# A change to a kernel

A Trainium2 kernel in Tile for eight cores. Each change is traced through the code before it is run; then its result is given, and at the end why.

## The inputs

From the reference program:

~~~python
D_MODEL = 1024
BATCH = 1
SEQ = 1024
DEPTH = 1
HEAD_DIM = 64
ROPE_THETA = 10000.0
EPS = 1e-6
ATTN_SCALE = HEAD_DIM ** -0.5
Q_BLOCK = 128
DSA_HEADS = 8
DSA_Q_RANK = 256
DSA_KV_RANK = 128
IDX_HEADS = 8
IDX_DIM = 64
IDX_SCALE = IDX_HEADS ** -0.5 * IDX_DIM ** -0.5
DSA_TOPK_MAX = 256
NSA_HEADS = 8
NSA_KV_HEADS = 2
NSA_GROUP = NSA_HEADS // NSA_KV_HEADS
CMP_BLOCK = 32
CMP_STRIDE = 16
SLC_BLOCK = 64
SLC_COUNT = 16
WINDOW = 512
FORCE_BONUS = 1e4
MIX_WIDTH = DSA_HEADS * HEAD_DIM + NSA_HEADS * HEAD_DIM
IN_SIZES = (DSA_Q_RANK, DSA_KV_RANK, IDX_DIM, IDX_HEADS,
            NSA_HEADS * HEAD_DIM, 3 * 2 * NSA_KV_HEADS * HEAD_DIM, NSA_HEADS * 3)
IN_WIDTH = sum(IN_SIZES)
MEM_LEN = 256
XATTN_HEADS = 4
XATTN_HEAD_DIM = 128
D_FF = 4 * D_MODEL
kernel_name = "hybrid_dsa_nsa_memory_block"
~~~

The reference program's inputs, by name, type and shape, before any split over the cores:

~~~text
x: bfloat16 [1, 1024, 1024]
mem: bfloat16 [1, 256, 1024]
norm1_g: bfloat16 [1, 1024]
w_in: bfloat16 [1, 1024, 1760]
dsa_cq_g: bfloat16 [1, 256]
dsa_ckv_g: bfloat16 [1, 128]
w_dsa_uq: bfloat16 [1, 256, 512]
w_dsa_ukv: bfloat16 [1, 128, 128]
w_idx_q: bfloat16 [1, 256, 512]
idx_k_ln_g: bfloat16 [1, 64]
idx_k_ln_b: bfloat16 [1, 64]
dsa_qn_g: bfloat16 [1, 64]
dsa_kn_g: bfloat16 [1, 64]
nsa_cmp_pe: bfloat16 [1, 2, 32, 64]
w_nsa_cmp: bfloat16 [1, 2, 32, 64, 64]
nsa_qn_g: bfloat16 [1, 64]
nsa_kn_g: bfloat16 [1, 3, 64]
w_out: bfloat16 [1, 1024, 1024]
norm2_g: bfloat16 [1, 1024]
mem_norm_g: bfloat16 [1, 1024]
w_xq: bfloat16 [1, 1024, 512]
w_xk: bfloat16 [1, 1024, 512]
w_xv: bfloat16 [1, 1024, 512]
xq_norm_g: bfloat16 [1, 128]
xk_norm_g: bfloat16 [1, 128]
w_xo: bfloat16 [1, 512, 1024]
norm3_g: bfloat16 [1, 1024]
w_ff_in: bfloat16 [1, 1024, 4096]
w_ff_out: bfloat16 [1, 4096, 1024]
~~~

## The kernel

This version passes the check below. Parts that the changes do not touch are left out, as marked.

~~~python
import numpy as np
import concourse.bass as bass
import concourse.tile as tile
from concourse import mybir
F32 = mybir.dt.float32
F16 = mybir.dt.float16
BF16 = mybir.dt.bfloat16
ALU = mybir.AluOpType
ACT = mybir.ActivationFunctionType
AX = mybir.AxisListType
NEG = -1.0e30
EPS = 1e-6
NITER = 12
NWARM = 8
ALLC = [list(range(8))]
def input_shard_spec():
    return {
        "mem": (None, "hbm", None),
        "w_xk": (None, None, ("core_a", "core_b")),
        "w_xv": (None, None, ("core_a", "core_b")),
    }
def _bf16(a):
    import ml_dtypes
    return np.ascontiguousarray(a, dtype=np.float32).astype(ml_dtypes.bfloat16)
def _tables():
    inv = (10000.0 ** (-np.arange(32) / 32)).astype(np.float32)
    def cs(pos):
        ang = pos.astype(np.float32)[:, None] * inv[None]
        c, s = np.cos(ang), np.sin(ang)
        return np.concatenate([c, c, -s, s], -1).astype(np.float32)
    i = np.arange(128)
    rope = np.stack([cs(8 * i + c) for c in range(8)])
    ropec = np.zeros((128, 128), np.float32)
    ropec[:63] = cs(np.arange(63) * 16 + 31)
    hh, ii = i // 16, i % 16
    rk, ik = i // 16, i % 16
    dm = np.zeros((8, 128, 128), np.float32)
    wm = np.zeros((8, 128, 128), np.float32)
    cm = np.zeros((8, 128, 8, 63), np.float32)
    fm = np.zeros((8, 128, 8, 128), np.float32)
    n = np.arange(63)
    for c in range(8):
        valid = (ik[None] < ii[:, None]) | ((ik[None] == ii[:, None]) & (rk[None] <= c))
        dm[c] = np.where(valid, 0, NEG)
        wm[c] = np.where(valid, NEG, 0)
        for ib in range(8):
            t = 128 * ib + 8 * ii + c
            cm[c, :, ib] = np.where(16 * n[None] + 31 <= t[:, None], 0, NEG)
        tk = 128 * np.arange(8)[:, None] + (8 * ik + rk)[None]
        fm[c] = np.where(tk[None] <= (8 * i + c)[:, None, None], 0, NEG)
    core = np.concatenate([dm, wm, cm.reshape(8, 128, 504), fm.reshape(8, 128, 1024)], -1)
    rep = np.zeros((128, 8, 8, 16), np.float32)
    rept = np.zeros((128, 8, 128), np.float32)
    for ib in range(8):
        for q in range(16):
            rep[16 * ib + q, ib, :, q] = 1
        rept[i, ib, 16 * ib + ii] = 1
    hm = (hh[:, None] == np.arange(8)[None]).astype(np.float32)
    shared = np.concatenate([rep.reshape(128, 1024), rept.reshape(128, 1024), np.eye(128, dtype=np.float32), hm], -1)
    sharedf = np.concatenate([np.eye(128, dtype=np.float32), ropec, np.broadcast_to(255.0 - np.arange(9, dtype=np.float32), (128, 9))], -1)
    return rope, _bf16(core), _bf16(shared), sharedf
def kernel(tc, ins, outs):
    nc = tc.nc
# ... lines 64 to 67 left out
    shared_d = nc.inline_tensor(shared_np, name="tb_shared")
    ones_d = nc.inline_tensor(np.ones((1, 4096), np.float16), name="tb_ones")
    sharedf_d = nc.inline_tensor(sharedf_np, name="tb_sharedf")
    V, S, G, T, Y = nc.vector, nc.scalar, nc.gpsimd, nc.tensor, nc.sync
# ... lines 72 to 75 left out
    with tc.sbuf_pool(name="pp", bufs=1) as pp, tc.psum_pool(name="ps", bufs=1) as ps:
        cnt = [0]
        def P(shape, dt, name, pool=pp, tag=None, bufs=1):
            cnt[0] += 1
            return pool.tile(shape, dt, name=f"{name}_{cnt[0]}", tag=tag or f"{name}_{cnt[0]}", bufs=bufs)
        def PS(n, dt=F32, tag="a", bufs=2):
            cnt[0] += 1
            return ps.tile([128, n], dt, name=f"ps{tag}_{cnt[0]}", tag=f"ps{tag}", bufs=bufs)
        def row_bc(dst, ap1d, n, eng):
            eng.dma_start(out=dst, in_=ap1d.rearrange("(o n) -> o n", o=1).broadcast_to([128, n]))
# ... lines 86 to 90 left out
        idb = P([128, 128], BF16, "idb")
        idf = sharedf[:, 0:128]
        ropec = sharedf[:, 128:256]
# ... lines 94 to 97 left out
        id16 = P([128, 128], F16, "id16")
        onesb = P([128, 128], BF16, "onesb")
        MKV = P([128, 8, 256], F16, "MKV")
        xg = P([128, 2, 128], BF16, "xg")
        epsc = P([128, 1], F32, "epsc")
        V.memset(epsc[:], EPS)
        def rstd_of(ss, n, dim, pool, name, parts=128, newton=False):
            r = P([128, n], F32, name + "r", pool)
            if not newton:
                S.activation(r[0:parts], ss, ACT.Ln, scale=1.0 / dim, bias=epsc[0:parts])
                S.activation(r[0:parts], r[0:parts], ACT.Exp, scale=-0.5)
                return r
            a = P([128, n], F32, name + "a", pool)
            V.tensor_scalar(a[:], ss, 1.0 / dim, EPS, op0=ALU.mult, op1=ALU.add)
            l = P([128, n], F32, name + "l", pool)
            S.activation(l[:], a[:], ACT.Ln)
            S.activation(r[:], l[:], ACT.Exp, scale=-0.5)
            y2 = P([128, n], F32, name + "y2", pool)
            V.tensor_tensor(y2[:], r[:], r[:], op=ALU.mult)
            V.tensor_tensor(y2[:], y2[:], a[:], op=ALU.mult)
            V.tensor_scalar(y2[:], y2[:], -0.5, 1.5, op0=ALU.mult, op1=ALU.add)
            V.tensor_tensor(r[:], r[:], y2[:], op=ALU.mult)
            return r
        pb_cm = tc.sbuf_pool(name="pb", bufs=1)
        pb = pb_cm.__enter__()
        pa_cm = tc.sbuf_pool(name="pa", bufs=1, side="right", reuse_waits="tile")
        ap = pa_cm.__enter__()
        w_in = P([128, 8, 1760], BF16, "w_in", ap, tag="win")
        core = P([128, 1784], BF16, "core", pb)
        rope = P([128, 128], F32, "rope", pb)
        g1 = P([128, 1024], BF16, "g1", ap)
        Y.dma_start(out=x_sb[:], in_=x_d.rearrange("(i c) d -> i c d", c=8)[:, bass.ds(pid, 1), :].rearrange("i c d -> i (c d)"))
        row_bc(g1[:], w["norm1_g"], 1024, S)
        S.dma_start(out=idb[:], in_=shared_d[:, 2048:2176])
        def w_in_load(a, b):
            Y.dma_start(out=w_in[:, :, a:b], in_=w["w_in"][:, a:b].rearrange("(k p) n -> p k n", p=128))
# ... lines 134 to 144 left out
        hg = P([128, 8, 64], BF16, "hg", pb)
        def gld(slot, ap1d, n=64):
            row_bc(hg[:, slot:slot + n // 64, :].rearrange("p a b -> p (a b)"), ap1d, n, G)
# ... lines 148 to 161 left out
        for dup in range(2):
            for kv in range(2 - dup):
                Y.dma_start(out=wcmp[64 * dup:64 * dup + 64, kv],
                            in_=w["w_nsa_cmp"][kv].rearrange("(j c) d e -> c d j e", c=8)[bass.ds(pid, 1)].rearrange("c d j e -> (c d) j e"))
        pe_r = P([8, 64], BF16, "pe_r", ap)
        Y.dma_start(out=pe_r[:], in_=w["nsa_cmp_pe"].rearrange("a (j c) d -> c (a j) d", c=8)[bass.ds(pid, 1)].rearrange("c a d -> (c a) d"))
        m8 = P([128, 4096], BF16, "m8", tag="wxA")
        mem, gm = m8[:, 0:1024], m8[:, 1024:2048]
        wxkv = m8[:, 2048:4096].rearrange("p (k n) -> p k n", k=8)
        dm, wm = core[:, 0:128], core[:, 128:256]
        fmm = core[:, 760:1784]
        ms_cm = tc.manual_schedule(engines={mybir.EngineType.PE, mybir.EngineType.DVE, mybir.EngineType.Activation, mybir.EngineType.Pool})
        ms_cm.__enter__()
        V.memset(onesb[:], 1.0)
        V.memset(x1[:, 0:512], 0.0)
        warm = PS(512, F32, "p", 4)
        wsrc = x1[:, 0:256].bitcast(BF16)
        for _ in range(NWARM):
            T.matmul(warm[:], onesb[:], wsrc, start=True, stop=True)
        V.tensor_copy(id16[:], idb[:])
        vrow = P([128, 5, 65], F16, "vrow", ap)
        G.memset(vrow[:], 1.0)
        ones1 = P([1, 64], F32, "ones1", ap)
        G.memset(ones1[:], 1.0)
        vc = P([64, 2, 65], F16, "vc", pb)
        G.memset(vc[:], 1.0)
        tpos = P([128, 8, 8, 16], F16, "tpos", pb, tag="tpos")
        hgs = P([128, 2, 64], F32, "hgs", pb)
        K2 = P([128, 2, 1024], F16, "K2", pb)
        Q2 = P([128, 8, 128], F16, "Q2", pb)
        G.memset(Q2[0:64, :, 64:128], 0.0)
        G.memset(Q2[64:128, :, 0:64], 0.0)
        xg32 = P([128, 1024], F32, "xg32", pb, tag="rl", bufs=2)
        xhr = P([128, 1024], BF16, "xhr", ap, tag="r2a")
# ... lines 196 to 201 left out
        def x_tr(i, row, hf):
            xtp[i, hf] = PS(512, BF16, "a")
            for k in range(4):
                kk = 4 * hf + k
                T.transpose(xtp[i, hf][:, k * 128:(k + 1) * 128], row[:, kk * 128:(kk + 1) * 128], idb[:])
            S.copy(xT[i][:, 4 * hf:4 * hf + 4, :].rearrange("p a b -> p (a b)"), xtp[i, hf][:])
# ... lines 208 to 218 left out
        def proj_mm(ci, hls=(0, 1), ks=range(8)):
            a, b = chunks[ci]
            for hl in hls:
                for k in ks:
                    T.matmul(pj[ci][:, 0:b - a], xT[hl][:, k, :], w_in[:, k, a:b], start=(k == 0 and hl == 0), stop=(k == 7 and hl == 1))
        def proj_evac(ci, act):
            a, b = chunks[ci]
            if act:
                S.activation(proj[:, a:b], pj[ci][:, 0:b - a], ACT.Copy, scale=rs1[:, 0:1])
            else:
                V.tensor_scalar(proj[:, a:b], pj[ci][:, 0:b - a], rs1[:, 0:1], None, op0=ALU.mult)
        kvn = proj[:, 968:1736].rearrange("p (b k g d) -> p b k g d", b=3, k=2, g=2)
        def rope_apply(dst, src, n, eng, table, parts=128, mid=None):
            c2 = table[0:parts, 0:64].unsqueeze(1).broadcast_to([parts, n, 64])
            en = "g" if eng is G else "v"
            t1, t2 = [P([128, n, 64], F32, f"rp{i}", ap, tag=f"rp{i}{en}_{n}") for i in (1, 2)]
            eng.tensor_tensor(t1[0:parts], src, c2, op=ALU.mult)
            if mid:
                mid()
            for half in range(2):
                s = table[0:parts, 64 + 32 * half:96 + 32 * half].unsqueeze(1).broadcast_to([parts, n, 32])
                eng.tensor_tensor(t2[0:parts, :, 32 * half:32 * half + 32], src[:, :, 32 - 32 * half:64 - 32 * half], s, op=ALU.mult)
            eng.tensor_tensor(dst, t1[0:parts], t2[0:parts], op=ALU.add)
        khl = P([128, 9, 2, 64], F16, "khl", ap)
        ktl = P([128, 10, 128], F16, "ktl", ap)
        KI = P([128, 8, 128], F16, "KI", ap)
        KR = P([128, 8, 5, 128], F16, "KR", ap)
        VG = P([128, 8, 5, 65], F16, "VG", pb)
        CP = P([128, 8, 256], F32, "CP", tag="wxB")
        KB = P([128, 5, 8, 8, 16], F16, "KB", pb)
        KBv = KB[:].rearrange("p s k r q -> p s (k r q)")
        KIv = P([128, 8, 8, 16], F16, "KIv", pb, tag="KIv")
        cgm = tc.collective(replica_groups=ALLC, shared_outs=[KI[:], KR[:], CP[0:63], VG[:]], sems=4)
        cg_ = cgm.__enter__()
        s0, s1, s2, s3 = cg_.sems
        st = P([128, 2], F32, "st", ap)
        j2 = P([128, 256], F32, "j2", ap)
        j3 = P([128, 128], F32, "j3", ap)
        mu = P([128, 1], F32, "mu", ap)
# ... lines 258 to 319 left out
        qsq1 = P([128, 8, 64], F32, "qsq1", pb, tag="KIv")
# ... lines 321 to 326 left out
        def q_proj(j):
            qp = PS(512, F32, "p", 4)
            n_ = 0
            for t in (cch, ccl):
                for k in range(2):
                    T.matmul(qp[:], t[:, k, :], w_uq[:, k, j * 512:(j + 1) * 512], start=(n_ == 0), stop=(n_ == 3))
                    n_ += 1
            return qp[:].rearrange("p (h d) -> p h d", h=8)
        def q_hilo(j, src, eng, hicopy):
            rope_apply(qr_[j], src, 8, eng, rope)
            hicopy(qh_[j][0], qr_[j].unsqueeze(2).broadcast_to([128, 8, 2, 64]))
            eng.tensor_tensor(qh_[j][1], qr_[j], qh_[j][0][:, :, 0], op=ALU.subtract)
# ... lines 339 to 378 left out
        i0 = cg_.remote_dma_broadcast_einops(KI[:], ktl[:, 5, :], remote_sem=s0, repeat="R p f -> S p R f")
        cg_.wait_inc(s0, i0, acquire=[KI[:]])
        for t in (m8[0:1, 0:1], m8[0:1, 1024:1025], m8[0:1, 2048:2049], xg[0:1, 0, 0:1], core[0:1, 0:1], gB[0:1, 0, 0:1]):
            G.memset(t, 0.0)
# ... lines 383 to 387 left out
        row_bc(xg[:, 0, :], w["xq_norm_g"], 128, Y)
        Y.dma_start(out=core[:], in_=core_d[bass.ds(pid, 1), :, :].rearrange("o p f -> (o p) f"))
        row_bc(gB[:, 0, :], w["norm2_g"], 1024, Y)
        row_bc(gB[:, 1, :], w["norm3_g"], 1024, Y)
        pep = PS(1024, BF16, "a")
        peT = P([64, 8], BF16, "peT", ap)
        T.transpose(pep[0:64, 0:8], pe_r[:], idb[0:8, 0:8])
        S.copy(peT[:], pep[0:64, 0:8])
        S.copy(kvs[:], kvp[:, 0:128])
        kx = kvn[:, 1:3, 0]
        kss = P([128, 5], F32, "kss", ap)
        kh4 = kh[:, 0:4].rearrange("p (a b) d -> p a b d", a=2)
        S.activation(khs[:, 0:4].rearrange("p (a b) d -> p a b d", a=2), kx, ACT.Square)
        S.activation(khs[:, 4], kvs[:, 0:64], ACT.Square)
        q_tr(0, [S.copy, V.tensor_copy], "a", 2)
        cst = PS(512, F32, "p", 4)
        for kv in range(2):
            for j in range(4):
                T.matmul(cst[0:1, kv * 64:(kv + 1) * 64], peT[:, kv * 4 + j:kv * 4 + j + 1], wcmp[0:64, kv, j, :], start=(j == 0), stop=(j == 3))
        csb = P([1, 2, 2, 64], F32, "csb", ap)
        S.copy(csb[:], cst[0:1, 0:128].rearrange("p (k d) -> p k d", k=2).unsqueeze(2).broadcast_to([1, 2, 2, 64]))
        G.tensor_tensor(selw, rept, wq[:].unsqueeze(2).broadcast_to([128, 8, 128]), op=ALU.mult)
        V.tensor_reduce(kss[:], khs, axis=AX.X, op=ALU.add)
        proj_mm(3, (1,))
        V.tensor_copy(KIv[:], KI[:].rearrange("p r (k q) -> p k r q", k=8))
        KIf = KIv[:].rearrange("p k r q -> p (k r q)")
        rk = rstd_of(kss[:], 5, 64, ap, "rk")
        proj_evac(3, True)
        rls = {}
        def ix_qk(bs, rl=None):
            sp = PS(512, F32, "p", 4) if rl is not None else PS(1024, F32, "a")
            if rl is None:
                rl = P([128, 2, 1024], F16, "rl", pb, tag="rl", bufs=2)
            o = 0
            for b in bs:
                nk = 128 * (b + 1)
                for c0 in range(0, nk, 512):
                    c1 = min(nk, c0 + 512)
                    st_ = (o + c0) % 512 == 0
                    T.matmul(sp[:, o + c0:o + c1], qT[0][0][:, b, :], KIf[:, c0:c1], start=st_, stop=False, skip_group_check=True)
                    T.matmul(sp[:, o + c0:o + c1], qT[0][1][0:64, b, :], KIf[0:64, c0:c1], start=False, stop=True, skip_group_check=True)
                rls[b] = (rl, o)
                o += nk
            S.activation(rl[:, 0, 0:o], sp[:, 0:o], ACT.Relu)
            return lambda: V.scalar_tensor_tensor(rl[:, 1, 0:o], sp[:, 0:o], 0.0, rl[:, 0, 0:o], op0=ALU.max, op1=ALU.subtract)
        def ix_sum(b):
            nk = 128 * (b + 1)
            rl, o = rls[b]
            for hl in range(2):
                for c0 in range(0, nk, 512):
                    c1 = min(nk, c0 + 512)
                    T.matmul(scp[c0 // 512][:, 0:c1 - c0], selw[:, b, :], rl[:, hl, o + c0:o + c1], start=(b == 7 and hl == 0), stop=(b == c0 // 128 and hl == 1), skip_group_check=True)
        scp = [PS(512, F32, "p", 4) for _ in range(2)]
        V.tensor_tensor(kh4, kx, rk[:, 0:4].rearrange("p (a b) -> p a b", a=2).unsqueeze(3).broadcast_to([128, 2, 2, 64]), op=ALU.mult)
        V.scalar_tensor_tensor(kh[:, 4], kvs[:, 0:64], rk[:, 4:5], hg[:, 3, :], op0=ALU.mult, op1=ALU.mult)
        V.tensor_tensor(kh4, kh4, hg[:, 1:3, :].unsqueeze(2).broadcast_to([128, 2, 2, 64]), op=ALU.mult)
        rope_apply(kr, kh, 5, V, rope)
        V.tensor_copy(khl[:, 0:5, 0, :], kr)
        V.tensor_tensor(khl[:, 0:5, 1, :], kr, khl[:, 0:5, 0, :], op=ALU.subtract)
        qss = P([128, 2, 8], F32, "qss", pb)
        qnv = proj[:, 456:968].rearrange("p (h d) -> p h d", h=8)
        S.activation(qsq2[:, 1], qnv, ACT.Square)
        lo7 = ix_qk([7])
        cp = PS(512, F32, "p", 4)
        T.matmul(cp[0:63, 0:256], ones1[:, 0:63], csb[:].rearrange("p a b c -> p (a b c)"), start=True, stop=False, skip_group_check=True)
        for kv in range(2):
            for g in range(2):
                for j in range(4):
                    o_ = cp[0:63, kv * 128 + g * 64:kv * 128 + g * 64 + 64]
                    if kv == 0:
                        T.matmul(o_, ktl[:, 6 + g, j:j + 125:2], wcmp[:, 0, j, :], start=False, stop=(j == 3), skip_group_check=True)
                    else:
                        T.matmul(o_, ktl[0:64, 8 + g, j:j + 125:2], wcmp[0:64, 1, j, :], start=False, stop=(j == 3), skip_group_check=True)
        lo6 = ix_qk([6])
        ktp = PS(1024, F16, "p", 4)
        for s_ in range(5):
            T.transpose(ktp[:, s_ * 128:(s_ + 1) * 128], khl[:, s_].rearrange("p a b -> p (a b)"), id16[:])
        S.copy(ktl[:, 0:5].rearrange("p a b -> p (a b)"), ktp[:, 0:640])
        lo3 = ix_qk([3], q2[:, 4096:4608].bitcast(F16).rearrange("p (t n) -> p t n", t=2))
        G.tensor_copy(vrow[:, 0:2, 0:64], kvn[:, 1, 1])
        G.tensor_copy(vrow[:, 2:4, 0:64], kvn[:, 2, 1])
        G.tensor_copy(vrow[:, 4, 0:64], kvs[:, 64:128])
        i2 = cg_.remote_dma_broadcast_einops(VG[:].rearrange("p k a b -> p k (a b)"), vrow[:].rearrange("p a b -> p (a b)"), remote_sem=s2, repeat="R (kb ii) f -> S (R ii) kb f", sizes=dict(ii=16))
        mrow = q2[:, 4608:5120].bitcast(F16)
        G.tensor_tensor(mrow, mem, gm, op=ALU.mult)
        lo7()
        V.tensor_reduce(qss[:, 1], qsq2[:, 1], axis=AX.X, op=ALU.add)
        rq2 = rstd_of(qss[:, 1], 8, 64, ap, "rq2")
        i1 = cg_.remote_dma_broadcast_einops(KR[:].rearrange("p r a b -> p r (a b)"), ktl[:, 0:5, :].rearrange("p a b -> p (a b)"), remote_sem=s1, repeat="R p f -> S p R f")
        lo6()
        lo3()
        V.tensor_tensor(qraw2, qnv, rq2[:].unsqueeze(2).broadcast_to([128, 8, 64]), op=ALU.mult)
        V.tensor_tensor(qraw2, qraw2, hgs[:, 1:2, :].broadcast_to([128, 8, 64]), op=ALU.mult)
        cpm = P([128, 256], F32, "cpm", ap, tag="cpm")
        S.copy(cpm[0:63], cp[0:63, 0:256])
        i3 = cg_.remote_dma_broadcast_einops(CP[0:63], cpm[0:63], remote_sem=s3, repeat="R p f -> S p R f")
        mss = P([128, 1], F32, "mss", ap)
        mj = P([128, 1024], BF16, "mj", ap, tag="junk")
        S.activation(mj[:], mem, ACT.Square, accum_out=mss[:])
        rm = rstd_of(mss[:], 1, 1024, pb, "rm")
        ix_sum(7)
        lo5 = ix_qk([5])
        rope_apply(qr_[2], qraw2, 8, V, rope, mid=lo5)
        cg_.wait_inc(s1, i1, acquire=[KR[:]])
        G.tensor_copy(qh_[2][0], qr_[2].unsqueeze(2).broadcast_to([128, 8, 2, 64]))
        G.tensor_tensor(qh_[2][1], qr_[2], qh_[2][0][:, :, 0], op=ALU.subtract)
        ix_sum(6)
        ix_sum(3)
# ... lines 496 to 498 left out
        for s_ in range(2):
            V.tensor_copy(KB[:, s_], KR[:, :, s_, :].rearrange("p r (k q) -> p k r q", k=8))
        for g in range(2):
            Y.dma_start(out=K2[64 * g:64 * g + 64, 0], in_=KBv[0:64, g])
        V.tensor_scalar(ge[:], proj[:, 1736:1760], -1.0, 80.0, op0=ALU.mult, op1=ALU.min)
        S.activation(ge[:], ge[:], ACT.Exp)
        V.tensor_scalar(ge[:], ge[:], 1.0, None, op0=ALU.add)
        V.reciprocal(gw[:], ge[:])
        gw16 = P([128, 24], F16, "gw16", ap)
        V.tensor_copy(gw16[:], gw[:])
        cg_.wait_inc(s2, i2, acquire=[VG[:]])
        cg_.wait_inc(s3, i3, acquire=[CP[0:63]])
        lo2 = ix_qk([2, 0, 1])
        lo2()
        for s_ in range(2, 5):
            G.tensor_copy(KB[:, s_], KR[:, :, s_, :].rearrange("p r (k q) -> p k r q", k=8))
        for g in range(2):
            Y.dma_start(out=K2[64 * g:64 * g + 64, 1], in_=KBv[0:64, 2 + g])
# ... lines 517 to 519 left out
        def sc_half(c):
            V.tensor_tensor(sc[:, c * 512:(c + 1) * 512], scp[c][:], fmm[:, c * 512:(c + 1) * 512], op=ALU.add)
            V.tensor_reduce(am2[:, c:c + 1], scp[c][:], axis=AX.X, op=ALU.max, apply_absolute_value=True)
        sc_half(1)
        def q2_copy(t):
            for g in range(2):
                S.copy(Q2[64 * g:64 * g + 64].rearrange("p b (h q) -> p b h q", h=8)[:, :, 4 * g:4 * g + 4], t[64 * g:64 * g + 64, :, 4 * g:4 * g + 4])
        q_tr(2, [S.copy, S.copy], also=q2_copy)
        ix_sum(2)
        ix_sum(1)
        ix_sum(0)
        sc_half(0)
        MROW = {"slc": 64, "win": 64, "dsa": 96, "cmp": 64}
        NM = {k: P([128, 1 if k == "cmp" else 2, 136 + MROW[k]], F16, f"negm_{k}", pb) for k in ("slc",)}
        NM["win"] = NM["slc"]
        for k in ("slc",):
            G.memset(NM[k][:], 0.0)
        def nm_at(kind, b, full=False):
            t = 0 if kind == "cmp" else (b // 2) % 2
            return NM[kind][:, t, b:b + 128] if full else NM[kind][:, t, MROW[kind] + b:MROW[kind] + b + 1]
        def lob(kind, b):
            return max(0, b - 4) if kind == "win" else 0
# ... lines 542 to 572 left out
        KS = {"slc": [0, 1], "win": [2, 3], "dsa": [4]}
# ... lines 574 to 597 left out
        KL = [KL4[0:65, i] for i in range(4)]
# ... lines 599 to 601 left out
        wod = P([128, 4, 1024], BF16, "wod", ap)
        won = P([128, 4, 1024], BF16, "won", pp, tag="wxB")
        Y.dma_start(out=won[:], in_=w["w_out"][512:1024, :].rearrange("(k p) n -> p k n", p=128))
        Y.dma_start(out=wod[:], in_=w["w_out"][0:512, :].rearrange("(k p) n -> p k n", p=128))
# ... lines 606 to 608 left out
        for k in range(4):
            Y.dma_start(out=W1[k][:], in_=w["w_ff_in"][k * 128:(k + 1) * 128, :])
        V.reciprocal(inv[:], psc[:])
        s16 = P([128, 1024], F16, "s16", pb)
        V.tensor_scalar(s16[:], sc[:], inv[:, 0:1], -4.0, op0=ALU.mult, op1=ALU.max)
        V.tensor_scalar(psc[:], amax[:], -(2.0 ** -36), None, op0=ALU.mult)
        kcr = CP[0:63, 0, 0:128].rearrange("p (g d) -> p g d", g=2)
        kcs = P([128, 2, 64], F32, "kcs", ap, tag="kcs")
        kc2 = P([128, 2], F32, "kc2", ap)
        kcn = P([128, 2, 64], F32, "kcn", ap)
        kcq = P([128, 2, 64], F32, "kcq", ap)
        kch = P([128, 2, 2, 64], F16, "kch", ap)
        kcT = P([128, 2, 63], F16, "kcT", pb)
        kcL = P([65, 2, 63], F16, "kcL", ap)
        G.memset(kcL[64:65], 1.0)
        mb = P([128, 8, 128], F16, "mb", pb)
        junk = mb[:].rearrange("p a b -> p (a b)")
        mid = P([128, 1], F32, "mid", pb)
        V.memset(mid[:], 0.0)
        cns = P([128, NITER], F32, "cns", pb)
        qn = qT[2]
        PTs, pvs, pvp = {}, {}, {}
        mrow_ps = PS(512, F32, "p", 4)
        def search(it, fill=None):
            half = 2.0 ** -(it + 1)
            cn = cns[:, it:it + 1]
            sg = P([128, 1], F32, "sg", pb, tag="sg")
            V.tensor_scalar(junk, s16[:], mid[:, 0:1], 0.0, op0=ALU.is_ge, op1=ALU.add, accum_out=cn)
            if fill:
                fill()
            V.tensor_scalar(sg[:], cn, 255.5, 0.5, op0=ALU.is_ge, op1=ALU.subtract)
            V.scalar_tensor_tensor(mid[:], sg[:], 2.0 * half, mid[:], op0=ALU.mult, op1=ALU.add)
        def row_pass(kind, bs):
            q = qT[1] if kind == "dsa" else qT[2]
            c0 = 128 * (bs[0] % 4)
            p0 = MROW[kind]
            n = 128 * len(bs)
            mr = PS(512, F32, "p", 4) if kind == "cmp" else mrow_ps
            for j, b in enumerate(bs):
                T.matmul(mr[:, c0 + 128 * j:c0 + 128 * j + 128], nm_at(kind, b, True), id16[:], start=True, stop=True, skip_group_check=True)
            S.copy(q[1][p0:p0 + 1, bs[0]:bs[0] + len(bs), :].rearrange("p b n -> p (b n)"), mr[p0:p0 + 1, c0:c0 + n])
        def keep_warm(n_):
            for _ in range(n_):
                T.matmul(mrow_ps[:], onesb[:], fmm[:, 0:512], start=True, stop=True, skip_group_check=True)
# ... lines 653 to 688 left out
            def finish():
                for kb, v, s0_ in tile_:
                    nv = len(v)
                    if dsa:
                        T.matmul(tpv[:, s0_:s0_ + nv, :], KLd[0:97, v[0] // 2, 128 * kb:128 * kb + 128], q[1][0:97, v[0]:v[0] + nv, :], start=False, stop=True, skip_group_check=True)
                        continue
                    for gi, kslot in enumerate(ks):
                        T.matmul(tpv[:, s0_:s0_ + nv, gw_ * gi:gw_ * (gi + 1)], KL[kslot][:, 128 * kb:128 * kb + 128], q[1][0:65, v[0]:v[0] + nv, gw_ * gi:gw_ * (gi + 1)],
                                 start=False, stop=True, skip_group_check=True)
                n = tile_[-1][2] + len(tile_[-1][1])
                S.activation(pt[:, 0:n, :].rearrange("p b n -> p (b n)"), tp[:, 0:n * 128], ACT.Exp)
            return finish
        def pv_pass(kind, b):
# ... lines 702 to 712 left out
            if b % 4 == 0 and kind != "dsa":
                pv_keep(kind, b // 4, pv)
        def pv_keep(kind, hb, pv):
            if kind not in pvs:
                pvs[kind] = P([128, 8, 65], F32, f"pvs_{kind}", pb)
            S.copy(pvs[kind][:, hb * 4:hb * 4 + 4, :].rearrange("p b c -> p (b c)"), pv[:, 0:260])
        def mem_kv():
            mkp = PS(512, F32, "p", 4)
            for k in range(8):
                T.matmul(mkp[:, 0:256], mT[:, k, :], wxkv[:, k, :], start=(k == 0), stop=(k == 7))
            S.activation(mkj[:], mkp[:, 0:128], ACT.Square, scale=rm[:, 0:1], accum_out=mks[:])
            S.activation(mkv[:, 128:256], mkp[:, 128:256], ACT.Copy, scale=rm[:, 0:1])
            S.activation(mkk[:], mkp[:, 0:128], ACT.Copy, scale=rm[:, 0:1])
            rmk = rstd_of(mks[:], 1, 128, ap, "rmk")
            return lambda: V.scalar_tensor_tensor(mkn2[:], mkk[:], rmk[:, 0:1], xgm[:], op0=ALU.mult, op1=ALU.mult)
        def mem_send():
            mkt = PS(1024, F16, "p", 4)
            T.transpose(mkt[:, 0:128], mkn2[:], id16[:])
            S.copy(mkv[:, 0:128], mkt[:, 0:128])
            i4 = cm_.remote_dma_broadcast_einops(MKV[:], mkv[:], remote_sem=s4, repeat="R p f -> S p R f")
            return lambda: cm_.wait_inc(s4, i4, acquire=[MKV[:]])
        mkv = P([128, 256], F16, "mkv", ap)
        mks = P([128, 1], F32, "mks", ap)
        mkj = P([128, 128], F32, "mkj", ap, tag="kcs")
        mkk = P([128, 128], F32, "mkk", ap)
        xgm = P([128, 128], F32, "xgm", ap)
        G.tensor_tensor(xgm[:], xg[:, 0, :], xg[:, 1, :], op=ALU.mult)
        G.tensor_scalar(xgm[:], xgm[:], float(128 ** -0.5), None, op0=ALU.mult)
        mkn2 = P([128, 128], F16, "mkn2", ap)
        sct = P([128, 1024], F32, "sct", pb, tag="rl", bufs=2)
        def pool_a():
            G.tensor_tensor(CP[0:63, 0:4], CP[0:63, 0:4], CP[0:63, 4:8], op=ALU.add)
            G.tensor_tensor(CP[0:63, 0:2], CP[0:63, 0:2], CP[0:63, 2:4], op=ALU.add)
            G.tensor_tensor(CP[0:63, 0], CP[0:63, 0], CP[0:63, 1], op=ALU.add)
            G.tensor_copy(vc[0:63, :, 0:64], CP[0:63, 0, 128:256].rearrange("p (g d) -> p g d", g=2))
        def pool_a2():
            for g in range(2):
                S.activation(kcs[0:63, g], kcr[:, g], ACT.Square, accum_out=kc2[0:63, g:g + 1])
            rkc = rstd_of(kc2[0:63], 2, 64, ap, "rkc", parts=63)
            G.tensor_tensor(kcn[0:63], kcr, rkc[0:63].unsqueeze(2).broadcast_to([63, 2, 64]), op=ALU.mult)
            G.tensor_tensor(kcn[0:63], kcn[0:63], hg[0:63, 0:1, :].broadcast_to([63, 2, 64]), op=ALU.mult)
            rope_apply(kcq[0:63], kcn[0:63], 2, G, ropec, parts=63)
            G.tensor_copy(kch[0:63, :, 0, :], kcq[0:63])
            G.tensor_tensor(kch[0:63, :, 1, :], kcq[0:63], kch[0:63, :, 0, :], op=ALU.subtract)
        qh1 = P([128, 2048], F16, "qh1", pb, tag="selw")
        qh_[1] = (qh1[:, 0:1024].rearrange("p (h b d) -> p h b d", h=8, b=2), qh1[:, 1024:1536].rearrange("p (h d) -> p h d", h=8))
        qr_[1] = P([128, 8, 64], F32, "qr1", pb, tag="KIv")[:]
        def pool_b():
            rq1 = rstd_of(qss[:, 0], 8, 64, pb, "rq1")
            G.tensor_tensor(qraw1[:], qraw1[:], rq1[:].unsqueeze(2).broadcast_to([128, 8, 64]), op=ALU.mult)
            G.tensor_tensor(qraw1[:], qraw1[:], hgs[:, 0:1, :].broadcast_to([128, 8, 64]), op=ALU.mult)
            rope_apply(qr_[1], qraw1[:], 8, G, rope)
            G.tensor_copy(qh_[1][0], qr_[1].unsqueeze(2).broadcast_to([128, 8, 2, 64]))
            G.tensor_tensor(qh_[1][1], qr_[1], qh_[1][0][:, :, 0], op=ALU.subtract)
        def pool_c():
            G.tensor_tensor(sct[:], sct[:], sc[:], op=ALU.add)
        def cmp_t():
            kcp = PS(1024, F16, "a")
            for g in range(2):
                T.transpose(kcp[:, g * 64:g * 64 + 63], kch[0:63, g].rearrange("p a b -> p (a b)"), id16[0:63, 0:63])
            kc2v = kcp[:, 0:128].rearrange("p (g n) -> p g n", g=2)
            S.copy(kcT[:], kc2v[:, :, 0:63])
            S.copy(kcL[0:64], kc2v[0:64, :, 0:63])
        def cmp_max():
            cs_ = PS(512, F32, "p", 4)
            csv = cs_[:, 0:504].rearrange("p (b n) -> p b n", b=8)
            T.matmul(cs_[:, 0:504], idb[:], core[:, 256:760], start=True, stop=False, skip_group_check=True)
            for b in range(8):
                for g in range(2):
                    T.matmul(csv[64 * g:64 * g + 64, b, :], qn[0][:, b, 64 * g:64 * g + 64], kcT[:, g, :], start=False, stop=True, skip_group_check=True)
            def red():
                cm32 = P([128, 8], F32, "cm32", ap)
                V.tensor_reduce(cm32[:], csv, axis=AX.X, op=ALU.max, negate=True)
                V.tensor_scalar(NM["cmp"][:, 0, 64:72], cm32[:], 60000.0, None, op0=ALU.min)
            return red
        def cmp_dg():
            row_pass("cmp", (0, 1, 2, 3))
            row_pass("cmp", (4, 5, 6, 7))
        PTc = P([128, 8, 128], F16, "PTc", pb, tag="qT01")
        def cmp_st():
            ctp = PS(1024, F32, "a")
            for b in range(8):
                o_ = ctp[0:63, b * 128:(b + 1) * 128]
                T.matmul(o_, core[:, 256 + 63 * b:256 + 63 * b + 63], idb[:], start=(b % 4 == 0), stop=False, skip_group_check=True)
            cv = ctp[0:63, :].rearrange("p (b n) -> p b n", b=8)
            for b0 in (0, 4):
                for g in range(2):
                    for hl in range(2):
                        T.matmul(cv[:, b0:b0 + 4, 64 * g:64 * g + 64], kcL[:, g, :] if hl else kcT[:, g, :], qn[hl][0:65 if hl else 128, b0:b0 + 4, 64 * g:64 * g + 64], start=False, stop=(hl == 1 and g == 1), skip_group_check=True)
            S.activation(PTc[0:63].rearrange("p a b -> p (a b)"), ctp[0:63, :], ACT.Exp)
        def cmp_pv():
            for hb in range(2):
                pv = PS(512, F32, "p", 4)
                for b in range(4 * hb, 4 * hb + 4):
                    for g in range(2):
                        T.matmul(pv[64 * g:64 * g + 64, (b % 4) * 65:(b % 4) * 65 + 65], PTc[0:63, b, 64 * g:64 * g + 64], vc[0:63, g, :], start=True, stop=True)
                pv_keep("cmp", hb, pv)
        y9 = P([128, 9], F32, "y9", pb)
        V.memset(y9[:], NEG)
        hi = P([128, 1], F32, "hi", pb)
        ch = P([128, 1], F32, "ch", pb)
        chs = P([128, NITER], F32, "chs", pb)
# ... lines 815 to 818 left out
        def fin0():
            V.tensor_scalar(hi[:], mid[:], half, None, op0=ALU.add)
            V.scalar_tensor_tensor(chs[:], cns[:], 255.5, cns[:], op0=ALU.is_lt, op1=ALU.mult)
            V.tensor_scalar(los[:], mid[:], -half - 2.0 ** -10, 1.001, op0=ALU.add, op1=ALU.mult)
            V.tensor_scalar(junk, s16[:], hi[:, 0:1], -60000.0, op0=ALU.is_ge, op1=ALU.mult)
            V.tensor_reduce(ch[:], chs[:], axis=AX.X, op=ALU.max)
            V.tensor_tensor(los[:], los[:], amax[:], op=ALU.mult)
        def fin1():
            V.scalar_tensor_tensor(y[:], junk, 1.0e25, sct[:], op0=ALU.mult, op1=ALU.add)
            V.tensor_scalar(ch[:], ch[:], 247.0, None, op0=ALU.max)
        def fin2():
            V.max(y9[:, 0:8], y[:])
            V.tensor_scalar(y9[:], y9[:], los[:, 0:1], None, op0=ALU.max)
            V.scalar_tensor_tensor(y9[:], ix9, ch[:, 0:1], y9[:], op0=ALU.is_equal, op1=ALU.mult)
            V.tensor_reduce(thr[:], y9[:], axis=AX.X, op=ALU.add)
            V.tensor_scalar(junk, sct[:], thr[:, 0:1], -60000.0, op0=ALU.is_lt, op1=ALU.mult)
            for bp in (3, 2, 1, 0):
                Y.dma_start(out=KLd[64:96, bp, 0:256 * bp + 256], in_=junk[32 * bp:32 * bp + 32, 0:256 * bp + 256])
            for k in (4, 5):
                V.memset(W1[k][0:1, 0:1], 0.0)
                Y.dma_start(out=W1[k][:], in_=w["w_ff_in"][k * 128:(k + 1) * 128, :])
# ... lines 840 to 843 left out
        id2 = id16[:].rearrange("p (k t i) -> p t k i", k=4, t=2)
        def o_tr(O, oT, b0, b1, cp):
            op_ = PS(512, F32, "p", 4)
            for b in range(b0, b1):
                for par in range(2):
                    T.matmul(op_[64 * par:64 * par + 64, (b - b0) * 64:(b - b0 + 1) * 64], O[:, b, :], id2[:, par], start=True, stop=True, skip_group_check=True)
            cp(oT[:, :, b0:b1, :], op_[:, 0:64 * (b1 - b0)].rearrange("p (b k i) -> p k b i", b=b1 - b0, k=4))
        def o_proj(oT, wo, last, nhs=(0, 1), ks=range(4), c0=0, c1=512):
            for nh in nhs:
                for k in ks:
                    T.matmul(xpa[nh][:, c0:c1], oT[:, k].rearrange("p b i -> p (b i)"), wo[:, k, nh * 512 + c0:nh * 512 + c1], start=False, stop=(last and k == 3), skip_group_check=True)
        def dsa_fin(hb):
            rec = P([128, 8], F32, "rec", ap, tag="rec", bufs=3)
            pvv = pvp["dsa", hb][:, 0:260].rearrange("p (b c) -> p b c", b=4)
            rs_ = slice(hb * 4, hb * 4 + 4)
            V.tensor_scalar(rec[:, rs_], pvv[:, :, 64], 1e-30, None, op0=ALU.max)
            V.reciprocal(rec[:, rs_], rec[:, rs_])
            V.tensor_tensor(Od[:, rs_, :], pvv[:, :, 0:64], rec[:, rs_].unsqueeze(2).broadcast_to([128, 4, 64]), op=ALU.mult)
        on = P([128, 8, 64], F32, "on", pb)
        gate = P([128, 8, 3], F32, "gate", pb)
        gsel = P([128, 8, 3, 8], F32, "gsel", ap)
        def gates():
            for b3 in range(3):
                G.tensor_tensor(gsel[:, :, b3, :], gps[:, :, b3:24:3], hm.unsqueeze(1).broadcast_to([128, 8, 8]), op=ALU.mult)
# ... lines 868 to 884 left out
        def tick(f=None, n_=1):
            for _ in range(n_):
                if dve:
                    dve.pop(0)(f)
                    f = None
            if f:
                f()
        def stream(pairs, hook, hook2):
            n_ = len(pairs)
            for i in range(n_ + 2):
                A = pairs[i] if i < n_ else None
                B = pairs[i - 1] if 1 <= i <= n_ else None
                C = pairs[i - 2] if i >= 2 else None
                bt = [] if B is None else ["cmp"] if B[0] == "cmp" else [(B[0], t) for t in st_tiles(*B)]
                def st_two():
                    fs = []
                    while bt and len(fs) < 2:
                        t = bt.pop(0)
                        fs.append(cmp_st if t == "cmp" else st_pass(*t))
                    for f in fs:
                        f()
# ... lines 906 to 932 left out
        QM = None
        mem_recv = None
        def hook(i):
            if i == 9:
                assert not dve
                V.tensor_reduce(gate[:], gsel[:], axis=AX.X, op=ALU.add)
                nsa_fin(0, "cmp")
            if i == 10:
                nsa_fin(1, "slc")
            if i == 11:
                nsa_fin(2, "win")
            if i == 12:
                mem_recv()
        def hook2(i):
            nonlocal xpa, QM, mem_recv
            if i == 1:
                S.activation(sct[:], tpos[:].rearrange("p a b c -> p (a b c)"), ACT.Copy, scale=psc[:, 0:1])
            if i == 2:
                pool_a2()
                gates()
                pool_c()
            if i == 3:
                V.tensor_reduce(qss[:, 0], qsq1[:], axis=AX.X, op=ALU.add)
                pool_b()
                dve.insert(1, lambda f, g_=mem_kv(): (f and f(), g_()))
            if i == 8:
                mem_recv = mem_send()
            if i == 6:
                QM = P([128, 8, 128], F16, "QM", pb, tag="qT00")
                q_tr(1, [S.copy, S.copy], hls=(0,))
                G.tensor_copy(QM[0:64], qT[1][0][0:64])
            if i == 7:
                q_tr(1, [S.copy, S.copy], hls=(1,))
                hot = rep[64:96, 4:6, :].rearrange("p b n -> p (b n)").unsqueeze(1).broadcast_to([32, 4, 256])
                for t in (QM[64:96], qT[1][1][64:96]):
                    G.tensor_copy(t.rearrange("p (a b) n -> p a (b n)", b=2), hot)
# ... lines 969 to 998 left out
        with tc.sbuf_pool(name="mp", bufs=1, reuse_waits="tile") as mp_:
# ... lines 1000 to 1013 left out
            def sumsq(src, name):
                j = P([128, 1024], BF16, name + "j", mp_, tag="nj")
                s_ = P([128, 2], F32, name + "s", mp_)
                for nh in range(2):
                    S.activation(j[:, nh * 512:(nh + 1) * 512], src[nh][:], ACT.Square, accum_out=s_[:, nh:nh + 1])
                return s_
# ... lines 1020 to 1060 left out
            def stay_warm(n_):
                for _ in range(n_):
                    T.matmul(qsp[:], id16[:], wxo[:, 0, 0:512], start=True, stop=True, skip_group_check=True)
# ... lines 1064 to 1114 left out
            for ci, (a, b) in enumerate(((0, 256), (256, 512), (512, 768), (768, 1024))):
# ... lines 1116 to 1120 left out
                with tc.collective(replica_groups=ALLC, shared_outs=[oall[:]], sems=1) as co:
                    (so,) = co.sems
                    io = co.remote_dma_broadcast_einops(oall[:], orow[:, a:b], remote_sem=so, repeat="R p f -> S p R f")
                    if ci:
                        G.dma_start(out=outv[:, :, a - 256:b - 256], in_=oprev[:])
                    co.wait_inc(so, io, acquire=[oall[:]])
                oprev = oall
                if ci == 3:
# ... lines 1129 to 1132 left out
~~~

## The check

Each version is built for the chip and then run in the instruction-level simulator with its race detector on. The run must end, and the outputs must be finite and agree with the reference within bounds. A version can fail by a data race, a semaphore race, a deadlock, NaN or inf, wrong values, a read of memory that it has not written, or a refusal by the build. The simulator fills memory that was never written with NaN and refuses most reads of bytes that still belong to an earlier tile. Tile gives a tile its slot at its first write; tiles of one tag take their slots in the order in which the code first writes them, while other ready work may be reordered; a deadlock over slots is found when the kernel is built. The race detector takes semaphore waits and drains, with what follows from them, as order. Queue order serves between TensorE's matmuls and transposes, except in the row-tile case below; on another engine it does not order a compute instruction's write after an earlier compute instruction's read, whatever the distance. It also counts as data races, when nothing orders them, two engines on one PSUM bank and 32-partition quadrant, reads included; two matmuls from different row tiles of one tiling mode into one bank and quadrant; and two Pool instructions in which different Q7 cores both read or both write the same 16 partitions, the cores being counted from each operand's start partition. A wait on an engine's compute instruction covers its earlier compute instructions. Most reads of SBUF or PSUM bytes last written under another tensor's name are refused, padding included.

## Change 1, to the kernel above

~~~diff
--- before.py
+++ after.py
@@ -32,6 +32,7 @@
     rope = np.stack([cs(8 * i + c) for c in range(8)])
     ropec = np.zeros((128, 128), np.float32)
     ropec[:63] = cs(np.arange(63) * 16 + 31)
+    ropec[64:127] = ropec[:63]
     hh, ii = i // 16, i % 16
     rk, ik = i // 16, i % 16
     dm = np.zeros((8, 128, 128), np.float32)
@@ -48,7 +49,11 @@
             cm[c, :, ib] = np.where(16 * n[None] + 31 <= t[:, None], 0, NEG)
         tk = 128 * np.arange(8)[:, None] + (8 * ik + rk)[None]
         fm[c] = np.where(tk[None] <= (8 * i + c)[:, None, None], 0, NEG)
-    core = np.concatenate([dm, wm, cm.reshape(8, 128, 504), fm.reshape(8, 128, 1024)], -1)
+    ct = np.zeros((8, 128, 8, 16), np.float32)
+    for c in range(8):
+        for g in range(2):
+            ct[c, 64 * g:64 * g + 63] = cm[c, :16].transpose(2, 1, 0)
+    core = np.concatenate([dm, wm, cm.reshape(8, 128, 504), fm.reshape(8, 128, 1024), ct.reshape(8, 128, 128)], -1)
     rep = np.zeros((128, 8, 8, 16), np.float32)
     rept = np.zeros((128, 8, 128), np.float32)
     for ib in range(8):
@@ -123,7 +128,7 @@
         pa_cm = tc.sbuf_pool(name="pa", bufs=1, side="right", reuse_waits="tile")
         ap = pa_cm.__enter__()
         w_in = P([128, 8, 1760], BF16, "w_in", ap, tag="win")
-        core = P([128, 1784], BF16, "core", pb)
+        core = P([128, 1912], BF16, "core", pb)
         rope = P([128, 128], F32, "rope", pb)
         g1 = P([128, 1024], BF16, "g1", ap)
         Y.dma_start(out=x_sb[:], in_=x_d.rearrange("(i c) d -> i c d", c=8)[:, bass.ds(pid, 1), :].rearrange("i c d -> i (c d)"))
@@ -169,7 +174,7 @@
         mem, gm = m8[:, 0:1024], m8[:, 1024:2048]
         wxkv = m8[:, 2048:4096].rearrange("p (k n) -> p k n", k=8)
         dm, wm = core[:, 0:128], core[:, 128:256]
-        fmm = core[:, 760:1784]
+        fmm = core[:, 760:1912]
         ms_cm = tc.manual_schedule(engines={mybir.EngineType.PE, mybir.EngineType.DVE, mybir.EngineType.Activation, mybir.EngineType.Pool})
         ms_cm.__enter__()
         V.memset(onesb[:], 1.0)
@@ -181,9 +186,9 @@
         V.tensor_copy(id16[:], idb[:])
         vrow = P([128, 5, 65], F16, "vrow", ap)
         G.memset(vrow[:], 1.0)
-        ones1 = P([1, 64], F32, "ones1", ap)
+        ones1 = P([1, 128], F32, "ones1", ap)
         G.memset(ones1[:], 1.0)
-        vc = P([64, 2, 65], F16, "vc", pb)
+        vc = P([128, 65], F16, "vc", pb)
         G.memset(vc[:], 1.0)
         tpos = P([128, 8, 8, 16], F16, "tpos", pb, tag="tpos")
         hgs = P([128, 2, 64], F32, "hgs", pb)
@@ -244,11 +249,11 @@
         KI = P([128, 8, 128], F16, "KI", ap)
         KR = P([128, 8, 5, 128], F16, "KR", ap)
         VG = P([128, 8, 5, 65], F16, "VG", pb)
-        CP = P([128, 8, 256], F32, "CP", tag="wxB")
+        CP = P([128, 8, 128], F32, "CP", tag="wxB")
         KB = P([128, 5, 8, 8, 16], F16, "KB", pb)
         KBv = KB[:].rearrange("p s k r q -> p s (k r q)")
         KIv = P([128, 8, 8, 16], F16, "KIv", pb, tag="KIv")
-        cgm = tc.collective(replica_groups=ALLC, shared_outs=[KI[:], KR[:], CP[0:63], VG[:]], sems=4)
+        cgm = tc.collective(replica_groups=ALLC, shared_outs=[KI[:], KR[:], CP[:], VG[:]], sems=4)
         cg_ = cgm.__enter__()
         s0, s1, s2, s3 = cg_.sems
         st = P([128, 2], F32, "st", ap)
@@ -404,8 +409,8 @@
         for kv in range(2):
             for j in range(4):
                 T.matmul(cst[0:1, kv * 64:(kv + 1) * 64], peT[:, kv * 4 + j:kv * 4 + j + 1], wcmp[0:64, kv, j, :], start=(j == 0), stop=(j == 3))
-        csb = P([1, 2, 2, 64], F32, "csb", ap)
-        S.copy(csb[:], cst[0:1, 0:128].rearrange("p (k d) -> p k d", k=2).unsqueeze(2).broadcast_to([1, 2, 2, 64]))
+        csb = P([1, 128], F32, "csb", ap)
+        S.copy(csb[:], cst[0:1, 0:128])
         G.tensor_tensor(selw, rept, wq[:].unsqueeze(2).broadcast_to([128, 8, 128]), op=ALU.mult)
         V.tensor_reduce(kss[:], khs, axis=AX.X, op=ALU.add)
         proj_mm(3, (1,))
@@ -449,11 +454,11 @@
         S.activation(qsq2[:, 1], qnv, ACT.Square)
         lo7 = ix_qk([7])
         cp = PS(512, F32, "p", 4)
-        T.matmul(cp[0:63, 0:256], ones1[:, 0:63], csb[:].rearrange("p a b c -> p (a b c)"), start=True, stop=False, skip_group_check=True)
+        T.matmul(cp[:, 0:128], ones1[:], csb[:], start=True, stop=False, skip_group_check=True)
         for kv in range(2):
             for g in range(2):
                 for j in range(4):
-                    o_ = cp[0:63, kv * 128 + g * 64:kv * 128 + g * 64 + 64]
+                    o_ = cp[64 * g:64 * g + 63, kv * 64:kv * 64 + 64]
                     if kv == 0:
                         T.matmul(o_, ktl[:, 6 + g, j:j + 125:2], wcmp[:, 0, j, :], start=False, stop=(j == 3), skip_group_check=True)
                     else:
@@ -478,9 +483,9 @@
         lo3()
         V.tensor_tensor(qraw2, qnv, rq2[:].unsqueeze(2).broadcast_to([128, 8, 64]), op=ALU.mult)
         V.tensor_tensor(qraw2, qraw2, hgs[:, 1:2, :].broadcast_to([128, 8, 64]), op=ALU.mult)
-        cpm = P([128, 256], F32, "cpm", ap, tag="cpm")
-        S.copy(cpm[0:63], cp[0:63, 0:256])
-        i3 = cg_.remote_dma_broadcast_einops(CP[0:63], cpm[0:63], remote_sem=s3, repeat="R p f -> S p R f")
+        cpm = P([128, 128], F32, "cpm", ap, tag="cpm")
+        S.copy(cpm[:], cp[:, 0:128])
+        i3 = cg_.remote_dma_broadcast_einops(CP[:], cpm[:], remote_sem=s3, repeat="R p f -> S p R f")
         mss = P([128, 1], F32, "mss", ap)
         mj = P([128, 1024], BF16, "mj", ap, tag="junk")
         S.activation(mj[:], mem, ACT.Square, accum_out=mss[:])
@@ -507,7 +512,7 @@
         gw16 = P([128, 24], F16, "gw16", ap)
         V.tensor_copy(gw16[:], gw[:])
         cg_.wait_inc(s2, i2, acquire=[VG[:]])
-        cg_.wait_inc(s3, i3, acquire=[CP[0:63]])
+        cg_.wait_inc(s3, i3, acquire=[CP[:]])
         lo2 = ix_qk([2, 0, 1])
         lo2()
         for s_ in range(2, 5):
@@ -612,14 +617,15 @@
         s16 = P([128, 1024], F16, "s16", pb)
         V.tensor_scalar(s16[:], sc[:], inv[:, 0:1], -4.0, op0=ALU.mult, op1=ALU.max)
         V.tensor_scalar(psc[:], amax[:], -(2.0 ** -36), None, op0=ALU.mult)
-        kcr = CP[0:63, 0, 0:128].rearrange("p (g d) -> p g d", g=2)
+        kcr = CP[:, 0:1, 0:64]
         kcs = P([128, 2, 64], F32, "kcs", ap, tag="kcs")
-        kc2 = P([128, 2], F32, "kc2", ap)
-        kcn = P([128, 2, 64], F32, "kcn", ap)
-        kcq = P([128, 2, 64], F32, "kcq", ap)
-        kch = P([128, 2, 2, 64], F16, "kch", ap)
-        kcT = P([128, 2, 63], F16, "kcT", pb)
-        kcL = P([65, 2, 63], F16, "kcL", ap)
+        kc2 = P([128, 1], F32, "kc2", ap)
+        kcn = P([128, 1, 64], F32, "kcn", ap)
+        kcq = P([128, 1, 64], F32, "kcq", ap)
+        kch = P([128, 3, 64], F16, "kch", ap)
+        kcS = P([128, 63], F16, "kcS", ap)
+        kcT = P([128, 128], F16, "kcT", pb)
+        kcL = P([65, 128], F16, "kcL", ap)
         G.memset(kcL[64:65], 1.0)
         mb = P([128, 8, 128], F16, "mb", pb)
         junk = mb[:].rearrange("p a b -> p (a b)")
@@ -741,19 +747,19 @@
         mkn2 = P([128, 128], F16, "mkn2", ap)
         sct = P([128, 1024], F32, "sct", pb, tag="rl", bufs=2)
         def pool_a():
-            G.tensor_tensor(CP[0:63, 0:4], CP[0:63, 0:4], CP[0:63, 4:8], op=ALU.add)
-            G.tensor_tensor(CP[0:63, 0:2], CP[0:63, 0:2], CP[0:63, 2:4], op=ALU.add)
-            G.tensor_tensor(CP[0:63, 0], CP[0:63, 0], CP[0:63, 1], op=ALU.add)
-            G.tensor_copy(vc[0:63, :, 0:64], CP[0:63, 0, 128:256].rearrange("p (g d) -> p g d", g=2))
+            G.tensor_tensor(CP[:, 0:4], CP[:, 0:4], CP[:, 4:8], op=ALU.add)
+            G.tensor_tensor(CP[:, 0:2], CP[:, 0:2], CP[:, 2:4], op=ALU.add)
+            G.tensor_tensor(CP[:, 0], CP[:, 0], CP[:, 1], op=ALU.add)
+            G.tensor_copy(vc[:, 0:64], CP[:, 0, 64:128])
         def pool_a2():
-            for g in range(2):
-                S.activation(kcs[0:63, g], kcr[:, g], ACT.Square, accum_out=kc2[0:63, g:g + 1])
-            rkc = rstd_of(kc2[0:63], 2, 64, ap, "rkc", parts=63)
-            G.tensor_tensor(kcn[0:63], kcr, rkc[0:63].unsqueeze(2).broadcast_to([63, 2, 64]), op=ALU.mult)
-            G.tensor_tensor(kcn[0:63], kcn[0:63], hg[0:63, 0:1, :].broadcast_to([63, 2, 64]), op=ALU.mult)
-            rope_apply(kcq[0:63], kcn[0:63], 2, G, ropec, parts=63)
-            G.tensor_copy(kch[0:63, :, 0, :], kcq[0:63])
-            G.tensor_tensor(kch[0:63, :, 1, :], kcq[0:63], kch[0:63, :, 0, :], op=ALU.subtract)
+            S.activation(kcs[:, 0:1], kcr, ACT.Square, accum_out=kc2[:])
+            rkc = rstd_of(kc2[:], 1, 64, ap, "rkc")
+            G.tensor_scalar(kcn[:], kcr, rkc[:, 0:1], None, op0=ALU.mult)
+            G.tensor_tensor(kcn[:], kcn[:], hg[:, 0:1, :], op=ALU.mult)
+            rope_apply(kcq[:], kcn[:], 1, G, ropec)
+            G.tensor_copy(kch[:, 0:1], kcq[:])
+            G.tensor_copy(kch[:, 2:3], kch[:, 0:1])
+            G.tensor_tensor(kch[:, 1:2], kcq[:], kch[:, 0:1], op=ALU.subtract)
         qh1 = P([128, 2048], F16, "qh1", pb, tag="selw")
         qh_[1] = (qh1[:, 0:1024].rearrange("p (h b d) -> p h b d", h=8, b=2), qh1[:, 1024:1536].rearrange("p (h d) -> p h d", h=8))
         qr_[1] = P([128, 8, 64], F32, "qr1", pb, tag="KIv")[:]
@@ -768,18 +774,18 @@
             G.tensor_tensor(sct[:], sct[:], sc[:], op=ALU.add)
         def cmp_t():
             kcp = PS(1024, F16, "a")
-            for g in range(2):
-                T.transpose(kcp[:, g * 64:g * 64 + 63], kch[0:63, g].rearrange("p a b -> p (a b)"), id16[0:63, 0:63])
-            kc2v = kcp[:, 0:128].rearrange("p (g n) -> p g n", g=2)
-            S.copy(kcT[:], kc2v[:, :, 0:63])
-            S.copy(kcL[0:64], kc2v[0:64, :, 0:63])
+            for i in range(2):
+                T.transpose(kcp[:, i * 128:(i + 1) * 128], kch[:, i:i + 2].rearrange("p a b -> p (a b)"), id16[:])
+            S.copy(kcS[0:64], kcp[0:64, 0:63])
+            S.copy(kcS[64:128], kcp[64:128, 192:255])
+            S.copy(kcT[:], kcp[:, 0:128])
+            S.copy(kcL[0:64], kcp[0:64, 0:128])
         def cmp_max():
             cs_ = PS(512, F32, "p", 4)
             csv = cs_[:, 0:504].rearrange("p (b n) -> p b n", b=8)
             T.matmul(cs_[:, 0:504], idb[:], core[:, 256:760], start=True, stop=False, skip_group_check=True)
             for b in range(8):
-                for g in range(2):
-                    T.matmul(csv[64 * g:64 * g + 64, b, :], qn[0][:, b, 64 * g:64 * g + 64], kcT[:, g, :], start=False, stop=True, skip_group_check=True)
+                T.matmul(csv[:, b, :], Q2[:, b, :], kcS[:], start=False, stop=True, skip_group_check=True)
             def red():
                 cm32 = P([128, 8], F32, "cm32", ap)
                 V.tensor_reduce(cm32[:], csv, axis=AX.X, op=ALU.max, negate=True)
@@ -788,24 +794,22 @@
         def cmp_dg():
             row_pass("cmp", (0, 1, 2, 3))
             row_pass("cmp", (4, 5, 6, 7))
-        PTc = P([128, 8, 128], F16, "PTc", pb, tag="qT01")
+        PTc = P([128, 8, 64], F16, "PTc", pb, tag="qT01")
         def cmp_st():
-            ctp = PS(1024, F32, "a")
-            for b in range(8):
-                o_ = ctp[0:63, b * 128:(b + 1) * 128]
-                T.matmul(o_, core[:, 256 + 63 * b:256 + 63 * b + 63], idb[:], start=(b % 4 == 0), stop=False, skip_group_check=True)
-            cv = ctp[0:63, :].rearrange("p (b n) -> p b n", b=8)
-            for b0 in (0, 4):
+            ctp = PS(512, F32, "p", 4)
+            cv = ctp[:].rearrange("p (b n) -> p b n", b=8)
+            cmT = core[:, 1784:1912].rearrange("p (b i) -> p b i", b=8).unsqueeze(2).broadcast_to([128, 8, 4, 16])
+            T.matmul(ctp[:], idb[:], cmT, start=True, stop=False, skip_group_check=True)
+            for hl in range(2):
                 for g in range(2):
-                    for hl in range(2):
-                        T.matmul(cv[:, b0:b0 + 4, 64 * g:64 * g + 64], kcL[:, g, :] if hl else kcT[:, g, :], qn[hl][0:65 if hl else 128, b0:b0 + 4, 64 * g:64 * g + 64], start=False, stop=(hl == 1 and g == 1), skip_group_check=True)
-            S.activation(PTc[0:63].rearrange("p a b -> p (a b)"), ctp[0:63, :], ACT.Exp)
+                    T.matmul(cv[64 * g:64 * g + 64], (kcL if hl else kcT)[:, 64 * g:64 * g + 64], qn[hl][0:65 if hl else 128, :, 64 * g:64 * g + 64], start=False, stop=(hl == 1), skip_group_check=True)
+            S.activation(PTc[:].rearrange("p a b -> p (a b)"), ctp[:], ACT.Exp)
         def cmp_pv():
             for hb in range(2):
                 pv = PS(512, F32, "p", 4)
                 for b in range(4 * hb, 4 * hb + 4):
                     for g in range(2):
-                        T.matmul(pv[64 * g:64 * g + 64, (b % 4) * 65:(b % 4) * 65 + 65], PTc[0:63, b, 64 * g:64 * g + 64], vc[0:63, g, :], start=True, stop=True)
+                        T.matmul(pv[64 * g:64 * g + 64, (b % 4) * 65:(b % 4) * 65 + 65], PTc[64 * g:64 * g + 63, b, :], vc[64 * g:64 * g + 63, :], start=True, stop=True)
                 pv_keep("cmp", hb, pv)
         y9 = P([128, 9], F32, "y9", pb)
         V.memset(y9[:], NEG)
@@ -947,12 +951,12 @@
             nonlocal xpa, QM, mem_recv
             if i == 1:
                 S.activation(sct[:], tpos[:].rearrange("p a b c -> p (a b c)"), ACT.Copy, scale=psc[:, 0:1])
+                pool_c()
             if i == 2:
                 pool_a2()
+                V.tensor_reduce(qss[:, 0], qsq1[:], axis=AX.X, op=ALU.add)
                 gates()
-                pool_c()
             if i == 3:
-                V.tensor_reduce(qss[:, 0], qsq1[:], axis=AX.X, op=ALU.add)
                 pool_b()
                 dve.insert(1, lambda f, g_=mem_kv(): (f and f(), g_()))
             if i == 8:
~~~

### Trace

1. Diff in order.
- `ropec[64:127]` copies rows 0-62; rows 63 and 127 stay zero.
- `ct` is (8,128,8,16), zero at rows 63 and 127; `core` grows from 1784 to 1912 columns, and `fmm` with it.
- `ones1` [1,128], `vc` [128,65], `CP` [128,8,128] (tag wxB), `csb` [1,128], `cpm` [128,128].
- `cp` puts the group on partitions 64g and kv on columns.
- `kcr`, `kc2`, `kcn`, `kcq`, `kch` [128,3,64], new `kcS`, `kcT` [128,128], `kcL` [65,128].
- `pool_a`, `pool_a2`, `cmp_t`, `cmp_max`, `cmp_st` (PSUM tag "a" to "p"), `PTc` [128,8,64] (tag qT01), `cmp_pv`.
- `pool_c` moves to hook2(1), the `qss[:, 0]` reduce to hook2(2).

2. Are all of `cp`'s bytes written? `T.matmul(cp[:, 0:128], ones1[:], csb[:], start=True` has K=1, M=128, N=128, so every partition receives the bias and every quadrant's bits are cleared then set. The later matmuls, g=0 into rows 0-62 and g=1 into 64-126, add with `start=False`. Rows 63 and 127 hold the bias alone: finite. `ktl[0:64, ...]` for kv=1 uses row start 0 for both g, so no second row tile enters a quadrant. `cpm` and `CP[:]` are then fully written, and the wait is `acquire=[CP[:]]`. Clean.

3. Does the layout agree? Columns 0:64 are K and 64:128 are V: `kcr = CP[:, 0:1, 0:64]`, and `vc[:, 0:64]` takes 64:128. `vc` column 64 keeps 1.0. `won` reuses wxB at 8192 bytes, CP now needs 4096; the slot is sized to the larger. Consistent.

4. `pool_a2`: `kc2[:]` is [128,1]; `rstd_of` with the default `parts=128` writes all of r. `hg[:, 0:1, :]` was broadcast to 128 partitions by `gld`. `rope_apply(kcq[:], kcn[:], 1, G, ropec)` uses fresh tags `rp1g_1`, `rp2g_1`, with both halves of t2 written. On partitions 63 and 127 `ropec` is zero, so `kcq` is 0 there. `kch` slots: 0 hi, 1 lo, 2 hi. Clean.

5. `cmp_t`: i=0 transposes (hi, lo) into columns 0:128; i=1 transposes (lo, hi) into 128:256. `kcS[0:64]` is hi for group 0, columns 0-62. `kcS[64:128]` reads partitions 64-127, columns 192-254: hi for group 1. `kcT[:]` is hi over lo, 128 columns; `kcL[0:64]` is hi. `kcL[64:65]` was memset to 1.0 across all 128 columns. All written before use.

6. `cmp_max`: `Q2[:, b, :]` is block diagonal, zeroed by the two memsets and filled by `q2_copy`; with `kcS` one matmul gives both groups. The product drops the low halves, but this maximum only shifts a softmax, so the ratio cancels. The mask still comes from `core[:, 256:760]`. Values fine.

7. `cmp_st` geometry: `cmT` is [128,8,4,16], 512 columns, one bank. `ct[c, 64g+n, b, ii]` equals `cm[c, ii, b, n]`, and the mask depends on the query only through i%16, so broadcasting over 4 heads is right. `start=True` covers the whole bank on all quadrants; each g then adds into its own quadrants with a full-row operand (K=128 or 65). PSUM rules hold.

8. What reaches rows 63 and 127 of `ctp`? The stationary `[:, 64 * g:64 * g + 64]` has 64 columns, so `cv` row 63 is computed, unlike before, when 63 rows were written. Mask there: zero. Key there: zero, so the dot product is 0. The `kcL` ones row times row 64 of `qn[1]` remains.
- That row comes from `row_pass("cmp", ...)`, carrying `cm32` clamped: `min(-max, 60000.0)`.
- Core 0, b=0, ii=0: t=0. `16*n+31 <= 0` fails for every n, so all 63 masks are -1e30 and the negated maximum is 1e30, clamped to 60000, which fp16 holds.
- Rows 0-62: -1e30 + 60000, exp gives 0. Row 63: 0 + 0 + 60000.
- Middle case b=4, ii=8: t=576, valid blocks exist, the row adds minus an ordinary maximum; exp is moderate. Last, b=7: the same.

9. Then `S.activation(PTc[:].rearrange("p a b -> p (a b)"), ctp[:], ACT.Exp)` covers all 128 partitions. exp(60000) exceeds fp32 (limit near 88.7) and fp16, so inf is written at PTc[63, 0, ii] and PTc[127, 0, ii]. It happens for every query with t < 31: ii 0 to 2 on all cores, ii=3 on cores 0 to 6, four heads each. It does not depend on the data.

10. Does the inf reach an output? `cmp_pv` reads `PTc[64 * g:64 * g + 63, b, :]`, which excludes rows 63 and 127. So the printed code contains it in PTc. The check, however, names NaN or inf as a failure, and the question's category includes values on the way. The surrounding code clamps for this: `ge` takes `op1=ALU.min` with 80.0 before its Exp, although reciprocal of inf would give a harmless 0. That supports the reading that an intermediate inf counts.

11. `cmp_pv` row tiles: g=0 starts at row 0 and g=1 at row 64, writing partitions 0-63 and 64-127 of one bank. The quadrants differ, so no row-tile clash. `start=True` clears only the quadrants written.

12. Moved work: `pool_c` follows the Activation write of `sct` and reads `sc`, computed earlier; Tile orders it. The reduce of `qsq1` precedes `pool_b`, whose `qr1` takes the KIv slot later. `ctp` on tag "p" competes with `mrow_ps` and the pv tiles among 4 slots; `st_pass`, `pv_pass` and parts of `stream` are left out, so a slot cycle cannot be traced. `core` grows by 256 bytes while CP shrinks by 4096 without changing its slot; other tiles shrink.

13. Weighing: layout, masks and PSUM order agree. The one certain defect is inf written to PTc rows 63 and 127 on every schedule. It stays unread, so a check of outputs alone would let it through; a check along the way would stop there. Slot pressure on "p" is only possible. The forecast is inf on the way.

Verdict before the run: it produces NaN or inf (chance of passing: 32 in 100).

### Result

The version produced NaN or inf.

~~~text
concourse.bass_interp.WorkerFailure: Worker process crashed during simulation: 2 (exit code 1), 3 (exit code 1), 4 (exit code 1), 5 (exit code 1), 6 (exit code 1)
Worker 2 raised bass_rust.NonfiniteError: dt.float32@psp_272_1278_set:[[512, 128], [1, 512]]_acted has 33 nonfinite elements, 0.05035400390625%
(The other workers' errors are in this exception's `raised`, and on stderr.)
~~~

## Trying a fix

Steps 8 and 9 found it: `psp_272` is `ctp`, 512 columns. Rows 63 and 127, four heads and four `ii` with t < 31 on worker 2 give 32 of its 33 nonfinite elements; the other is likely a large negated maximum there. `ct` must mask both rows.

~~~diff
--- before.py
+++ after.py
@@ -50,5 +50,5 @@
         tk = 128 * np.arange(8)[:, None] + (8 * ik + rk)[None]
         fm[c] = np.where(tk[None] <= (8 * i + c)[:, None, None], 0, NEG)
-    ct = np.zeros((8, 128, 8, 16), np.float32)
+    ct = np.full((8, 128, 8, 16), NEG, np.float32)
     for c in range(8):
         for g in range(2):
~~~

Rows 63 and 127 now hold -1e30 plus at most about 60000, so Exp gives 0 whatever the query; the loops still overwrite rows 0-62 and 64-126 with the real mask. No size, tile or instruction changes, and -1e30 is finite in bf16 as in `cm`. The remaining risk is a fault later in the run that the inf hid, such as an ordering or a value error behind `cmp_st`. Chance of passing: 85 in 100.

The patched version passed the check.

The run confirms that masking rows 63 and 127 removes the nonfinite Exp results, and that the checker found no second fault behind them; the patched version was not run on a chip. The source of the 33rd element stays a likelihood. The patch cures the fault and gives up nothing. Zeroing row 64 of `kcL` at columns 63 and 127 would also do: Exp would give 1 there.

## Why change 1 failed

The rule that decides the case comes from the message: an Exp result must be finite, read or not. The earlier kernel was protected by 63-column stationaries and `ctp[0:63, :]`, so the padding never reached Exp. `cmp_pv` reads `PTc[64 * g:64 * g + 63, b, :]`, so the inf would have reached no output.

On a chip only the checker objects, since no instruction reads those two rows (not run).

The trace in hindsight. The forecast was right, and steps 8 and 9 decided it. So "exp is moderate" in step 8 was unproven for queries with a visible block: one more element was nonfinite, at an index that the message does not print.

Step 12's "other tiles shrink" is false: `ones1`, `kcT` and `kcL` grow and `kcS` is new, though all by little. The patched version passed with the layout of the change untouched. The result settles step 10's doubt, that an unread intermediate inf counts, and step 12's, since a deadlock over slots is found when the kernel is built and this version was built and ran. Step 6 rested on left-out lines of `q_tr` for what `Q2` holds, and step 12 on `stream`, `st_pass` and `pv_pass`.

To carry over. When a change widens an Exp from the valid rows to padded rows, work out mask plus bias on the padding for the extreme query, because the simulator rejects inf there even if nothing reads it.
